# A change to a kernel

A Trainium2 kernel in raw Bass. Each change is traced through the code before it is run; then its result is given, and at the end why.

## The inputs

From the reference program:

~~~python
D_MODEL = 1024
BATCH = 1
SEQ = 512
DEPTH = 1
HEAD_DIM = 64
SCALE = HEAD_DIM ** -0.5
EPS = 1e-6
NEG = -1e30
DIL_PAIRS = ((128, 1), (512, 4), (2048, 16))
N_DIL_GROUPS = len(DIL_PAIRS)
HEADS_A = 8
WIDTH_A = N_DIL_GROUPS * HEADS_A * HEAD_DIM
OUT_A = HEADS_A * HEAD_DIM
ROT_DIM_A = HEAD_DIM // 4
THETA_PARTIAL = 500000.0
HEADS_B_Q = 8
HEADS_B_KV = 2
WIDTH_B_Q = HEADS_B_Q * HEAD_DIM
WIDTH_B_KV = HEADS_B_KV * HEAD_DIM
OUT_B = WIDTH_B_Q
Q_BLOCK = 128
GRID_W = 64
THETA_AXIAL = 10000.0
N_BRANCHES = 2
IN_COLS = 3 * WIDTH_A + WIDTH_B_Q + 2 * WIDTH_B_KV + N_BRANCHES * D_MODEL
N_EXPERTS = 32
TOP_K = 4
D_FF = 1024
SWIGLU_LIMIT = 7.0
SWIGLU_ALPHA = 1.702
EXPERT_BLOCK = 128
DEPTH_2 = 2
CHUNK = 64
NEG_INF = -1e30
N_BRANCH = 3
BR_WIDTH = 512
SGU_BLOCK = 128
SGU_GROUPS = 8
SGU_GROUP_DIM = BR_WIDTH // SGU_GROUPS
MLA_HEADS = 8
MLA_NOPE = 64
MLA_ROPE = 32
MLA_V = 64
MLA_QK = MLA_NOPE + MLA_ROPE
MLA_Q_RANK = 256
MLA_KV_RANK = 128
ROPE_BASE = 10000.0
def setup_inputs(seed=0):
    out = dict(first_inputs(seed))
    for name, value in second_inputs(seed + 1).items():
        if name != "x":
            out[name + "_2"] = value
    return out
def setup_inputs(seed=0):
    import zlib
    import numpy as np
    out = dict(_drawn_inputs(seed))
    spreads = {}
    factors = {'b_gate': 6.055,
     'kn_a': 4.745,
     'qn_b': 3.036,
     'b_gate_up': 3.193,
     'b_down': 3.562,
     'sgu_ln_b_2': 5.314,
     'mla_q_norm_g_2': 5.081,
     'mla_kv_norm_g_2': 3.425}
    for name, (base, spread) in spreads.items():
        noise = np.random.default_rng([zlib.crc32(name.encode()), seed]).standard_normal(out[name].shape)
        drawn = base * np.exp(spread * noise) if base else spread * noise
        out[name] = __import__('jax').numpy.asarray(drawn.astype(out[name].dtype))
    for name, factor in factors.items():
        out[name] = (out[name] * factor).astype(out[name].dtype)
    return out
~~~

## The kernel

This version passes the check below. Parts that the changes do not touch are left out, as marked.

~~~python
from contextlib import ExitStack
import numpy as np
import concourse.bass as bass
from concourse import mybir
P = 128
S = 512
TT = S // P
D = 1024
E = 64
EPS = 1e-6
NEG = -1e30
ATT_SCALE = E ** -0.5
DILATIONS = ((128, 1), (512, 4), (2048, 16))
GRID_W = 64
NE, TOPK = 32, 4
LIMIT, ALPHA = 7.0, 1.702
BS = 96
LPE = -(-S // BS)
WAYS = 1 << 14
PART = -(-WAYS // BS)
MAXBLK = S * TOPK // BS + NE
# ... lines 22 to 24 left out
I32 = mybir.dt.int32
U32 = mybir.dt.uint32
# ... lines 27 to 58 left out
        ("ident", np.eye(P)), ("ropeA_c", tiled(ca)), ("ropeA_s", tiled(sa)),
# ... lines 60 to 64 left out
        ("iota_p", np.tile(np.arange(P) * PART, (P, 1))), ("slot1", tiled(np.arange(S * TOPK)) + 1),
# ... lines 66 to 80 left out
def build(nc, A, out):
    ctx = ExitStack()
    with ctx:
        consts = constant_parts()
# ... lines 85 to 91 stand in the diff
        for n, a in consts:
            CO[n] = off
            off += a.shape[1]
# ... lines 95 to 97 left out
        MASKA = off
        MW = TT * WIDE
        off += MW // 2
        SC = off
        PTS = SC + 3072
        QST = PTS + 1536
        SM = QST + 1536
        GROW = SM + 1024
        BIG = GROW + 1536
        LB = BIG + 6144
        POST = MASKA
        def v(o, n, p=P, p0=0):
            return AR[p0:p0 + p, o:o + n]
        def v2(o, a, b, p=P, p0=0):
            return AR[p0:p0 + p, o:o + a * b].rearrange("p (a b) -> p a b", a=a)
# ... lines 113 to 116 left out
        ident = v(CO["ident"], P)
        x3 = v2(X, TT, D)
        hT = v2(HT, 8, S)
        Wh = [v2(W, 4, 512), v2(W + 2048, 4, 512)]
        names = ("ident_in x0_in x1_in x2_in x3_in x_nat x_done post_in gains_in const_in mask_in grow_in norm_sq norm_ms norm_sd norm_h tr tr_free "
                 "w0_in w1_in w0_free wb0_in wb1_in mm ev qk_sq qk_ms qk_sd qk_ready "
                 "biased qk sm p_rdy normed pt_rdy pt_free pv o_done "
# ... lines 124 to 138 stand in the diff
            return count + BASE
        def apart(eng, count):
            if not isinstance(count, int):
                eng.sem_inc(SEM["seen"])
        V, AC, G, PE = nc.vector, nc.scalar, nc.gpsimd, nc.tensor
        ENG = {"pe": PE, "act": AC, "dve": V, "pool": G}
        def fence(who, eng, c):
            ENG[who].drain().then_inc(SEM[who + "_done"], 1)
            for other in ("pe", "act", "dve", "pool"):
                if other != who:
                    eng.wait_ge(SEM[other + "_done"], c.of("fence") + 1)
                    apart(eng, c.of("fence") + 1)
            c["fence"] = c.of("fence") + 1
        def sp_after(sp, c):
            for other in ("pe", "act", "dve", "pool"):
                sp.wait_ge(SEM[other + "_done"], c.of("fence"))
                apart(sp, c.of("fence"))
        class Stage:
            def __init__(self, counts, sp=None, pe=None, act=None, dve=None, pool=None, lead=None, fenced=True):
                self.counts = counts
                self.fenced = fenced
                self.lead = lead
                self.of_sp, self.of_pe, self.of_act, self.of_dve, self.of_pool = sp, pe, act, dve, pool
            def done(self, c):
                c.step(self.counts)
            def sp(self, sp, c):
                if self.fenced:
                    c["fence"] = c.of("fence") + 1
                if self.of_sp:
                    self.of_sp(sp, c)
                self.done(c)
            def pe(self, pe, c):
                if self.fenced:
                    fence("pe", pe, c)
                if self.of_pe:
                    self.of_pe(pe, c)
                self.done(c)
            def act(self, act, c):
                if self.fenced:
                    fence("act", act, c)
                if self.of_act:
                    self.of_act(act, c)
                self.done(c)
            def dve(self, dve, c):
                if self.fenced:
                    fence("dve", dve, c)
                if self.of_dve:
                    self.of_dve(dve, c)
                self.done(c)
            def pool(self, pool, c):
                if self.fenced:
                    fence("pool", pool, c)
                if self.of_pool:
                    self.of_pool(pool, c)
                self.done(c)
# ... lines 194 to 203 left out
        def tr_out(eng, who, c, k, dst, cnt, m=P):
            eng.wait_ge(SEM["tr"], up(c.of("tr") + k + 1))
# ... lines 206 to 209 left out
            if who == "act":
                AC.activation(dst, src, ACT.Copy).then_inc(SEM["tr_free"], 1)
            else:
                V.tensor_copy(dst, src).then_inc(SEM["tr_free"], 1)
        def dense_sp(sp, c, k, src, plain=0, quartered=0, done=None):
            D_, F = c.of("D") + plain, c.of("F") + quartered
            M = c.of("M") + (plain if done is None else done)
            for h in range(2):
# ... lines 218 to 226 left out
                sp.dma_start(dst, s_).then_inc(SEM["w0_in" if h == 0 else "w1_in"], 16)
        def dense_pe(pe, c, k, lhsT, kt, ncols, before=None, moving=None, early=None):
            T, L = c.of("T") + k, c.of("L") + k
            for h in range(2):
                pe.wait_ge(SEM["w0_in" if h == 0 else "w1_in"], 16 * L + 16)
# ... lines 232 to 257 left out
        class Quarters:
# ... lines 259 to 277 left out
            def mix(self, dve, c, f, n=512, some=(0, 1, 2, 3)):
                L, F, w = c.of("L") + f, c.of("F") + f, n // 2
                for i in some:
                    name, x, y, last_use = (("T1", "B12", "B11", 3), ("T2", "B22", "T1", 4),
                                            ("T3", "B22", "B12", 6), ("T4", "B21", "T2", 7))[i]
                    dve.wait_ge(SEM["w0_in" if i == 0 else "w1_in"], 16 * L + 16)
# ... lines 284 to 327 left out
            def act(self, act, c, k, f, i, n=512, across=False):
                T, F, w = c.of("T") + k, c.of("F") + f, 256 if across else n // 2
                bank, after, read = ((0, 1, 3), (2, 3, 1), (0, 4, 2), (0, 6, 0))[i]
# ... lines 331 to 333 left out
            def dve(self, dve, c, k, f, i, dst, n=512, across=False):
# ... lines 335 to 341 left out
                bank, after, put = ((1, 2, 1), (2, 5, 3), (None, 6, 4), (3, 7, 4))[i]
# ... lines 343 to 353 left out
        NORM = {"norm_sq": 4, "norm_ms": 4, "norm_sd": 4, "norm_h": 4, "grow": 1, "tr": 8}
        class Norm:
# ... lines 356 to 378 left out
            def scale(self, dve, c, tt):
# ... lines 380 to 397 left out
        def first_norm():
            def act_(act, c):
# ... lines 400 to 406 left out
            def dve_(dve, c):
# ... lines 408 to 417 left out
        def rotate(dst, src, tc, ts, nh, nb, half, paired=False):
# ... lines 419 to 436 left out
        def qk_tile(k, cfg, prev, next_n=512):
# ... lines 438 to 456 left out
            def act_(act, c):
# ... lines 458 to 494 left out
            def dve_(dve, c):
                for tt in range(TT):
# ... lines 497 to 516 left out
                    nb, half, tc, ts = cfg["rope"]
# ... lines 518 to 548 left out
        def constants():
            def sp_(sp, c):
                for tt in range(TT):
                    sp.dma_start(x3[:, tt], A["x"][0].rearrange("(u r) d -> r u d", r=4)[tt]).then_inc(SEM[f"x{tt}_in"], 16)
                norm_mix.lead(sp, c)
                sp.dma_start(v(CON, P), A["consts"][:, 0:P]).then_inc(SEM["ident_in"], 16)
                heads_1.lead(sp, c)
                sp.dma_start(v(CON + P, NCONST - P), A["consts"][:, P:NCONST]).then_inc(SEM["const_in"], 16)
                sp.dma_start(v(GAINS, 512), A["qk_gains"].partition_broadcast(P)).then_inc(SEM["gains_in"], 16)
                sp.dma_start(v(MASKA, MW // 2).bitcast(BF16), A["masks"]).then_inc(SEM["mask_in"], 16)
            return Stage({}, sp=sp_)
        def project_first():
# ... lines 561 to 601 left out
            def sp_(sp, c):
                sp.wait_ge(SEM["norm_h"], up(4))
                sp.dma_start(x3, A["x"][0].rearrange("(t p) d -> p t d", p=P)).then_inc(SEM["x_nat"], 16)
                for i in range(1, 6):
                    dense_sp(sp, c.inside(i, QKC), 0, lambda h: rows(w_in, 8, h, i * 512, 512))
                dense_sp(sp, c, 6, lambda h: rows(w_in, 8, h, 4608, 512), quartered=6)
                dense_sp(sp, c, 7, lambda h: rows(w_in, 8, h, 5120, 256), quartered=7)
                for i in range(3):
                    dense_sp(sp, c, 8 + i, lambda h: rows(w_in, 8, h, i * 512 + 3072, 512), plain=i, quartered=8)
# ... lines 611 to 614 left out
        def attention(a):
# ... lines 616 to 618 left out
            tiles_of = [a["W"](i) // P for i in range(TT)]
# ... lines 620 to 696 left out
            def act_(act, c):
# ... lines 698 to 718 left out
            def dve_(dve, c):
# ... lines 720 to 732 left out
                    V.tensor_scalar(stat(0, u, 0, 2), stat(2, u, 0, 2), -a["scale"], None, ALU.mult).then_inc(SEM["sm"], 1)
# ... lines 734 to 798 left out
        def transpose_stage(items):
# ... lines 800 to 813 left out
            def dve_(dve, c):
# ... lines 815 to 826 left out
        def merge_stage(base, WB, GS, nbr, yT, w_branch, w_gate, gate_bias, gb_at, Q, early=None):
# ... lines 828 to 844 left out
            def sp_(sp, c0):
                sp_after(sp, c0)
                sp.dma_start(v(gb_at, nbr * D), gate_bias(c0).partition_broadcast(P)).then_inc(SEM["gb_in"], 16)
                for n in range(0, 2):
                    c = c0.inside(n, KC)
                    for b in range(nbr):
                        if n or b > over:
                            dense_sp(sp, c, b, gate_weights(c0, n, b), quartered=of_gates(n, b), done=-n * nbr)
                        if n or b >= over:
                            sp.wait_ge(SEM["mm"], up(4 * (c.of("M") + b)))
                            branch_weights(sp, c0, n, b)
# ... lines 856 to 886 left out
            def act_(act, c0):
                for n in range(0, 2):
                    c = c0.inside(n, KC)
                    for b in range(nbr):
                        def sig(tt):
                            act.wait_ge(SEM["sig_in"], up(c.of("sig") + 4 * b + tt + 1))
                            g = v(gate_at(n, b, tt), 512)
                            AC.activation(g, g, ACT.Sigmoid).then_inc(SEM["sig_out"], 1)
# ... lines 895 to 917 left out
            def dve_(dve, c0):
# ... lines 919 to 924 left out
                dve.wait_ge(SEM["gb_in"], 16 * c0.of("gb") + 16)
                for n in range(0, 2):
                    c = c0.inside(n, KC)
                    for b in range(nbr):
                        def result(i):
                            Q(c).dve(dve, c, b + of_gates(n, b), of_gates(n, b), i, v2(GS, TT, 512))
                        def logits(tt):
                            g = v(GS + 512 * tt, 512)
                            V.tensor_tensor(g, g, v(gb_at + b * D + n * 512, 512), ALU.add).then_inc(SEM["sig_in"], 1)
# ... lines 934 to 962 left out
        def out_products(mT, turn_last, w_out):
            def lead(sp, c0):
                dense_sp(sp, c0, 0, lambda h: rows(w_out(c0), 8, h, 0, 512))
            def sp_(sp, c0):
                dense_sp(sp, c0, 1, lambda h: rows(w_out(c0), 8, h, 512, 512), plain=1)
# ... lines 968 to 976 left out
        def out_stage(mT, turn_last, w_out):
            lead, sp0, pe0 = out_products(mT, turn_last, w_out)
            def sp_(sp, c):
                sp0(sp, c)
# ... lines 981 to 986 stand in the diff
            def dve_(dve, c0):
                dve.wait_ge(SEM["x_nat"], 16)
# ... lines 989 to 996 left out
            def act_(act, c):
# ... lines 998 to 1003 left out
            def pe_(pe, c):
# ... lines 1005 to 1013 left out
                pe.wait_ge(SEM["slot_in"], 48)
# ... lines 1015 to 1018 left out
                norm_ffn.turn(pe, c, 3)
                logits(2)
# ... lines 1021 to 1042 stand in the diff
            G.indirect_dma_start(out=v(XG, D), out_offset=None, in_=H2D,
                                 in_offset=bass.IndirectOffsetOnAxis(ap=v(TOK, 1).bitcast(U32), axis=0),
                                 bounds_check=S - 1, oob_is_err=False).then_inc(SEM["gathered"], 16)
        def router_stage():
# ... lines 1047 to 1053 left out
            Gm = v2(R + 1536, TT, NE)
            addrf = v(R + 1664, 16)
            addr = v(R + 1696, 16).bitcast(I32)
            at_b = v(R + 1776, 16).bitcast(I32)
            row_f, blk_f = v(R + 1808, 16), v(R + 1824, 16)
# ... lines 1059 to 1070 stand in the diff
                PE.matmul(PS[:, 1, 0:128], v(CO["before"], P), v(NOM + NE, 128), start=False, stop=True, skip_group_check=True)
                for q in range(3):
                    last = PE.matmul(PS[:, 1, 64 + NE * q:160], v(CO["ones"], P), v(NOM + NE, 96 - NE * q), start=False, stop=True,
                                     skip_group_check=True)
# ... lines 1075 to 1086 stand in the diff
                    last = PE.matmul(PS[:, 0, 0:LISTS], rows_at[:, a_], slots[:, a_].rearrange("p b e -> p (b e)"),
                                     start=(a_ == 0), stop=(a_ == 15))
                last.then_inc(SEM["listed"], 1)
                pe.wait_ge(SEM["column_rdy"], up(1))
# ... lines 1091 to 1107 stand in the diff
                    V.tensor_tensor(lg[:, tt], PS[:, tt, 0:NE], brow, ALU.add)
                    V.drain()
                    V.max(mx[:, tt], lg[:, tt])
# ... lines 1111 to 1123 left out
                V.tensor_reduce(v(R + 1800, 4), e4, AX.X, ALU.add)
                V.drain()
                V.reciprocal(v(R + 1800, 4), v(R + 1800, 4))
                V.drain()
# ... lines 1128 to 1133 stand in the diff
                dve.wait_ge(SEM["pos_mm"], up(1))
                V.tensor_scalar(posd, PS[:, 1, 0:TT * NE].rearrange("p (t e) -> p t e", t=TT), float(PART), None, ALU.mult)
                V.drain()
# ... lines 1137 to 1150 left out
                    V.scalar_tensor_tensor(v(R + 1856 + 16 * b, 16), blk_f, float(b), v(CO["slot1"], 16), ALU.is_equal, ALU.mult)
# ... lines 1152 to 1154 left out
                for tt in range(TT):
                    V.tensor_tensor(rows_at[:, 4 * tt:4 * tt + 4], v(CO["iota_p"], P).unsqueeze(1).to_broadcast([P, 4, P]),
                                    row_f[:, 4 * tt:4 * tt + 4].unsqueeze(2).to_broadcast([P, 4, P]), ALU.is_equal)
                    V.drain().then_inc(SEM["addr_rdy"], 1)
                cnt, nb, cum = v(TAB, NE), v(TAB + 32, NE), v(TAB + 64, NE)
# ... lines 1160 to 1164 left out
                of, few, row = v(FOUND + 4, 1), v(FOUND + 5, 1), v(FOUND + 6, 1)
                V.tensor_copy(cnt, PS[:, 1, 128:160])
                V.tensor_scalar(row, v(CO["slot1"], 1), -1.0, 0.25, ALU.add, ALU.mult)
# ... lines 1168 to 1201 left out
                V.tensor_copy(v(ALLR, LISTS).bitcast(I32), v(R + 512, LISTS))
                V.drain()
                V.tensor_scalar(v(ALLT, LISTS).bitcast(I32), v(ALLR, LISTS).bitcast(I32), 2, None, ALU.logical_shift_right)
                V.drain()
# ... lines 1206 to 1217 stand in the diff
                G.drain()
                pool.wait_ge(SEM["h2_out"], 16)
                gather(pool, 1)
            return Stage({}, sp=sp_, pe=pe_, act=act_, dve=dve_, pool=pool_, lead=lead, fenced=False)
        GU_, GV_ = HT + 3072, W + 3072
        RSC, BCUR = W + 2561, W + 2564
# ... lines 1224 to 1230 left out
        def expert_stage():
            xg, y = v(XG, D), v(Y_, D)
            xT = v2(XT, 8, P)
            aT = v2(AT_, 8, P)
            rsc, tok = (v(o, 1).bitcast(I32) for o in (RSC, TOK))
            def column(at, col):
# ... lines 1237 to 1251 stand in the diff
                        sp.wait_ge(SEM["ch_free"], up(free))
# ... lines 1253 to 1261 stand in the diff
                    pe.wait_ge(SEM["gathered"], 16 * n)
                    apart(pe, 16 * n)
                    for q in range(8):
                        last = PE.transpose(PS[:, 4 + q // 4, (q % 4) * P:(q % 4 + 1) * P], xg[:, q * P:(q + 1) * P], ident)
# ... lines 1266 to 1278 stand in the diff
                    def products(h, ks):
                        for k in ks:
                            for s in range(2):
                                last = PE.matmul(PS[HB * s:HB * (s + 1), 4 + h], xT[:, k, 0:HB], gate_up(2 * h + s, k),
# ... lines 1283 to 1307 left out
                    def down(more):
                        pe.wait_ge(SEM["y_rdy"], up(j))
                        apart(pe, j)
                        for f in range(8):
                            if f % 2 == 0:
                                arrived(4 + f // 2)
                            if f % 4 == 0:
                                pe.wait_ge(SEM["act_rdy"], up(2 * j + 1 + f // 4))
# ... lines 1316 to 1339 left out
                        gather_T(j + 2)
                        down(more)
                    with pe.If(few > 0):
# ... lines 1343 to 1357 stand in the diff
                        apart(act, 2 * j + h + 1)
                        AC.activation(v(SG_, 512), v(GS_, 512), ACT.Sigmoid, scale=ALPHA).then_inc(SEM["sig_g"], 1)
                    def rows_ready():
                        act.wait_ge(SEM["ch_free"], up(12 * j + 24))
                        apart(act, 12 * j + 24)
                        act.wait_ge(SEM["rows_out"], up(j))
                        apart(act, j)
                    def rows_of_block(more):
# ... lines 1366 to 1377 left out
                        if more:
                            for g in range(4):
                                last = AC.activation(v(Y_ + 256 * g, 256, QB, HB), PS[QB * g:QB * (g + 1), 7 - g // 2, 0:256], ACT.Copy)
                        last.then_inc(SEM["y_rdy"], 1)
                    with act.If(few > 0):
# ... lines 1383 to 1405 stand in the diff
                            return v(BCUR + o + 4 * h, 4).unsqueeze(2).to_broadcast([P, 4, P])
                        dve.wait_ge(SEM["gu_rdy"], up(2 * j + h + 1))
                        apart(dve, 2 * j + h + 1)
# ... lines 1409 to 1415 left out
                        V.scalar_tensor_tensor(v(US_, 512), v(US_, 512), 1.0, v(GS_, 512), ALU.add, ALU.mult)
                        V.drain()
                        dve.wait_ge(SEM["sig_g"], up(2 * j + h + 1))
# ... lines 1419 to 1474 stand in the diff
                        norm_pre.scale(dve, c, tt - 1)
                norm_pre.mean(dve, c, TT - 1)
                norm_pre.scale(dve, c, TT - 1)
            def act_(act, c):
                for tt in range(TT):
                    norm_pre.square(act, c, tt)
                    norm_pre.root(act, c, tt)
# ... lines 1482 to 1488 stand in the diff
                    sp.wait_ge(SEM["x_done"], up(8 + tt + 1))
                    sp.dma_start(out[0, tt * P:(tt + 1) * P], x3[:, tt]).then_inc(SEM["x_out"], 16)
                sp.wait_ge(SEM["x_out"], 64)
# ... lines 1492 to 1498 left out
        def fast_hT(k0, cols, across=(), normed=False):
            def lead(sp, c):
                dense_sp(sp, c, k0, lambda h: rows(w2(c), 8, h, *cols[0]))
            def sp_(sp, c, some=None):
                for k in some or range(1, len(cols)):
                    dense_sp(sp, c, k0 + k, lambda h: rows(w2(c), 8, h, *cols[k]), quartered=k)
# ... lines 1505 to 1507 left out
            def act_(act, c, k, *parts):
                for i in parts:
                    q2(c).act(act, c, k, k, i, cols[k][1], k in across)
            def dve_(dve, c, k, dst, *parts):
# ... lines 1512 to 1516 left out
        def sgu_stage():
# ... lines 1518 to 1520 left out
            def sp_(sp, c):
                sp.wait_ge(SEM["norm_h"], up(c.of("norm_h")))
                l = c.of("layer")
                sp.dma_start(v(POST, D), A["post_g_2"][bass.ds(l, 1)].rearrange("o w -> (o w)").partition_broadcast(P)).then_inc(
                    SEM["post_in"], 16)
                if l == 0:
                    norm_pre.lead(sp, c)
                sp.dma_start(v2(WS, 8, P), A["sgu_w_T"][bass.ds(l, 1)].rearrange("o s g t -> s (o g) t")).then_inc(SEM["ws_in"], 16)
                sp.dma_start(v(ROW, 1024), A["sgu_ln"][bass.ds(l, 1)].rearrange("o w -> (o w)").partition_broadcast(P)).then_inc(SEM["ws_in"], 16)
                sp.dma_start(v(SM + 32, 8), A["sgu_b_T"][bass.ds(l, 1)].rearrange("o t g -> t (o g)")).then_inc(SEM["ws_in"], 16)
                sp0(sp, c)
# ... lines 1532 to 1539 left out
            def act_(act, c):
# ... lines 1541 to 1553 left out
                AC.activation(st[:, 4:8], st[:, 4:8], ACT.Sqrt).then_inc(SEM["ln_sd"], 1)
# ... lines 1555 to 1561 left out
            def dve_(dve, c):
# ... lines 1563 to 1611 left out
        def latent_stages():
# ... lines 1613 to 1617 left out
            def sp_(sp, c):
                sp_after(sp, c)
                sp.dma_start(v2(UQ, 2, 768), uq(c).rearrange("(k p) n -> p k n", p=P)).then_inc(SEM["mla_in"], 16)
                sp.dma_start(v(UKV, 1024), ukv(c)).then_inc(SEM["mla_in"], 16)
                sp.dma_start(v(LROW, 384), A["mla_norms"][bass.ds(c.of("layer"), 1)].rearrange("o w -> (o w)").partition_broadcast(P)).then_inc(
                    SEM["bdown_in"], 16)
                sp0(sp, c)
            def act_(act, c):
# ... lines 1626 to 1635 left out
                AC.activation(st, st, ACT.Sqrt).then_inc(SEM["lat_sd"], 1)
# ... lines 1637 to 1647 left out
            def dve_(dve, c):
# ... lines 1649 to 1767 left out
        def chunk_stages():
            c0s = 1952 + 512
            lead, sp0, pe_, act0, dve0 = fast_hT(0, [(c0s, 512), (c0s + 512, 512), (c0s + 1024, 512)], across=(0, 1))
            def sp_(sp, c):
                sp_after(sp, c)
                rows_of(sp, c, (0,))
                sp0(sp, c, (1,))
                rows_of(sp, c, (1,))
                src = w2(c).rearrange("(k p) n -> p k n", p=P)[:, :, bass.ds(4512, 512)]
                sp.dma_start(v2(GATE_W, 8, 512), src).then_inc(SEM["fill_w"], 16)
                sp.dma_start(v(GATE_B, 512), A["gate_b_2"][bass.ds(c.of("layer"), 1)].rearrange("o w -> (o w)")[0:512].partition_broadcast(P)).then_inc(
                    SEM["fill_w"], 16)
                sp0(sp, c, (2,))
            def act_(act, c):
                act0(act, c, 0, 0, 1, 2)
                for tt in range(TT):
                    AC.activation(v(SC + 512 * tt, 512), v(YC + 512 * tt, 512), ACT.Sigmoid).then_inc(SEM["z_sig"], 1)
# ... lines 1785 to 1787 left out
            def dve_(dve, c):
# ... lines 1789 to 1804 left out
            def biases(pool, c0, pairs=(2, 3)):
                for p in pairs:
# ... lines 1807 to 1813 left out
                    G.drain()
                    for s in range(2):
                        G.memset(v(bias_at(p, s) + 448, 64, 64), NEG)
                    G.drain().then_inc(SEM["biased"], 1)
# ... lines 1818 to 1832 left out
            gate_fill = {"tiles": (0, 1, 2, 3), "units": ((0, 3), (4, 7), (8, 11), (12, 15)), "counts": {"fw": 2},
                         "ready": lambda pe, c: pe.wait_ge(SEM["fill_w"], 16 * c.of("fw") + 32),
# ... lines 1835 to 1842 left out
        def out_post_stage(mT, turn_last, w_out, YO):
# ... lines 1844 to 1847 left out
            def sp_(sp, c):
                products_sp(sp, c)
            def act_(act, c):
                more = c.of("layer") == 0
                for n in range(2):
                    for tt in range(TT):
# ... lines 1854 to 1856 left out
                        if n:
                            act.wait_ge(SEM["post_ms"], up(c.of("post_ms") + tt + 1))
                            AC.activation(st[:, tt:tt + 1], st[:, tt:tt + 1], ACT.Sqrt).then_inc(SEM["post_sd"], 1)
# ... lines 1860 to 1866 left out
            def dve_(dve, c):
                more = c.of("layer") == 0
                dve.wait_ge(SEM["post_in"], 16 * c.of("layer") + 16)
                for n in range(2):
                    for tt in range(TT):
                        s_ = st[:, tt:tt + 1]
                        dve.wait_ge(SEM["post_sq"], up(c.of("post_sq") + 4 * n + tt + 1))
                        if n:
                            V.tensor_tensor(s_, sq[:, tt:tt + 1], sq[:, 4 + tt:5 + tt], ALU.add)
                            V.drain()
                            V.tensor_scalar(s_, s_, 1.0 / D, EPS, ALU.mult, ALU.add).then_inc(SEM["post_ms"], 1)
                        V.tensor_tensor(yo[:, tt, n * 512:(n + 1) * 512], PS[:, tt], v(POST + 512 * n, 512), ALU.mult).then_inc(SEM["ev"], 1)
                        if n:
# ... lines 1880 to 1882 left out
                            V.scalar_tensor_tensor(x3[:, tt], yo[:, tt], s_, x3[:, tt], ALU.mult, ALU.add).then_inc(SEM["x_done"], 1)
# ... lines 1884 to 1888 left out
        norm_mix = Norm(lambda c: A["norm_mix_g"], lambda c: BIG, lambda act, c, tt: act.wait_ge(SEM[f"x{tt}_in"], 16))
        norm_ffn = Norm(lambda c: A["norm_ffn_g"], lambda c: BIG, lambda act, c, tt: act.wait_ge(SEM["ev"], up(unit(c, 1, tt))))
# ... lines 1891 to 1920 left out
        block = ctx.enter_context(nc.Block())
        @block.sync
        def _(sp):
# ... lines 1924 to 1933 left out
            out_1.lead(sp, c)
            out_1.sp(sp, c)
# ... lines 1936 to 1942 stand in the diff
                gating.sp(sp, cl)
                latents.lead(sp, cl)
# ... lines 1945 to 2092 left out
def kernel(**inputs):
# ... lines 2094 to 2097 left out
    A = {k: nc.dram_tensor(f"in_{k}", a.shape, mybir.dt.from_np(a.dtype), kind="ExternalInput").ap() for k, a in m.items()}
# ... lines 2099 to 2102 left out
~~~

## The check

Each version is built for the chip and then run in the instruction-level simulator with its race detector on. The run must end, and the outputs must be finite and agree with the reference within bounds. A version can fail by a data race, a semaphore race, a deadlock, NaN or inf, wrong values, a read of memory that it has not written, or a refusal by the build. The simulator fills memory that was never written with NaN and refuses most reads of bytes that still belong to an earlier tile. The race detector takes semaphore waits and drains, with what follows from them, as order. Queue order serves between TensorE's matmuls and transposes, except in the row-tile case below; on another engine it does not order a compute instruction's write after an earlier compute instruction's read, whatever the distance. It also counts as data races, when nothing orders them, two engines on one PSUM bank and 32-partition quadrant, reads included; two matmuls from different row tiles of one tiling mode into one bank and quadrant; and two Pool instructions in which different Q7 cores both read or both write the same 16 partitions, the cores being counted from each operand's start partition. A wait on an engine's compute instruction covers its earlier compute instructions. Most reads of SBUF or PSUM bytes last written under another tensor's name are refused, padding included.

## Change 1, to the kernel above

~~~diff
--- before.py
+++ after.py
@@ -85,7 +85,7 @@
         AR = ctx.enter_context(nc.sbuf_tensor("arena", [P, 53200], F32))
         PS = ctx.enter_context(nc.psum_tensor("banks", [P, 8, 512], F32))
         H2D = nc.dram_tensor("h2_rows", [S, D], F32, kind="Internal").ap()
-        YD = nc.dram_tensor("expert_rows", [S * TOPK, D], F32, kind="Internal").ap()
+        XD = nc.dram_tensor("x_sums", [S, D], F32, kind="Internal").ap()
         X, HT, W, CON = 0, 4096, 8192, 12288
         off = CON
         CO = {}
@@ -124,15 +124,16 @@
                  "gb_in sig_in sig_out applied "
                  "h2_out logit_mm top_rdy top_exp sel_rdy pos_mm addr_rdy listed gathered gmat_rdy table_rdy "
                  "slot_in ch0 ch1 ch2 ch3 ch4 ch5 ch6 ch7 ch_free xt xt_free gu_rdy gu_out act_g sig_g act_rdy rows_out "
-                 "y_rdy rsc_rdy tok_rdy scattered all_out bdown_in comb0 comb1 comb2 comb3 gt_rdy bias_added fin_mm x_out "
+                 "y_rdy rsc_rdy tok_rdy scattered all_out bdown_in comb0 comb1 comb2 comb3 gt_rdy x_out "
                  "column_rdy gt_mm row_mm ws_in ws_rdy sgu_mm sgu_seen mla_in raised_mm raised_ev sgu_in ln_sd lat_ms lat_sd lat_rdy "
                  "bias_rows0 bias_rows1 seen post_sq post_ms post_sd "
                  "part_mm part_out mixed_w mixed_h v_sum lat_sq z_sig "
+                 "sums_in gate_rows gates_listed gates_out sel_made comb_mm "
                  "fill_w fill_mm z_out "
                  "pe_done act_done dve_done pool_done").split()
         SEM = {n: ctx.enter_context(nc.semaphore(n)) for n in names}
         BASE = 16
-        FROM_ZERO = set("fill_w ident_in mla_in x0_in x1_in x2_in x3_in x_nat post_in gains_in const_in mask_in grow_in w0_in w1_in wb0_in wb1_in h2_out gb_in gathered slot_in ch0 ch1 ch2 "
+        FROM_ZERO = set("sums_in fill_w ident_in mla_in x0_in x1_in x2_in x3_in x_nat post_in gains_in const_in mask_in grow_in w0_in w1_in wb0_in wb1_in h2_out gb_in gathered slot_in ch0 ch1 ch2 "
                         "ch3 ch4 ch5 ch6 ch7 scattered bdown_in comb0 comb1 comb2 comb3 x_out ws_in bias_rows0 "
                         "bias_rows1 seen pe_done act_done dve_done pool_done".split())
         def up(count):
@@ -981,6 +982,7 @@
                 sp.wait_ge(SEM["mm"], up(made(c, 1, TT - 1)))
                 for u in range(1, 8):
                     weights_in(sp, u, lambda w, i: w[0, i])
+                sp.dma_start(v(Y_, D, NE, BS), A["b_down"]).then_inc(SEM["bdown_in"], 16)
                 sp.wait_ge(SEM["norm_h"], up(c.of("norm_h") + 4))
                 sp.dma_start(H2D.rearrange("(t p) d -> p t d", p=P), norm_ffn.hb(c)).then_inc(SEM["h2_out"], 16)
                 sp.wait_ge(SEM["h2_out"], 16)
@@ -1021,22 +1023,19 @@
                 logits(3)
             return Stage({"T": 2, "L": 2, "M": 2, "D": 2, **NORM}, sp=sp_, pe=pe_, dve=dve_, act=act_, lead=lead, fenced=False)
         R = SC
-        GATES, GT, BT = R + 2560, R + 2624, R + 3200
+        GATES, BT = R + 2560, R + 3200
         WR = R + 3712
         TAB = QST
         FOUND = TAB + 224 + NE * LPE
-        XG, XT, AT_, Y_, GS_, US_, SG_ = HT, HT + 1024, HT + 2048, W, W + 1024, W + 1536, W + 2048
+        XG, XT, AT_, GS_, US_, SG_ = HT, HT + 1024, HT + 2048, W + 1024, W + 1536, W + 2048
+        Y_, SEL, GLIST, TOKF = (BIG + 24576 + o for o in (0, 1024, 1536, 1792))
+        SUMS = (4, 6, 0, 2)
         LISTS = LPE * NE
-        BD = MASKA
         ALLR, ALLT, TOK = W + 2640, W + 2640 + LPE * NE, W + 2600
-        BE, BCOL, FEW, NBLK = SM + 64, SM + 128, SM + 192, SM + 256
+        BE, BCOL, FEW, LAST = SM + 64, SM + 128, SM + 192, SM + 256
         def weights_in(sp, u, of):
             to, src = (v(BIG + 4096 * u, 4096), of(A["w_up"], u)) if u < 4 else (v(BIG + 2048 * (u + 4), 2048), of(A["w_down"], u - 4))
             sp.dma_start(to, src).then_inc(SEM[f"ch{u}"], 16)
-        def down_biases(tt, bank):
-            for n in range(2):
-                last = PE.matmul(PS[:, bank + n], v(GT + tt * P, P, NE), v(BD + n * 512, 512, NE), start=True, stop=True)
-            last.then_inc(SEM["fin_mm"], 1)
         def gather(pool, n):
             pool.wait_ge(SEM["tok_rdy"], up(n))
             apart(pool, n)
@@ -1059,12 +1058,13 @@
             rows_at = v2(W, 16, P)
             slots = v3(HT + 1024, 16, LPE, NE)
             brow = v(R + 1728, NE)
+            gate_rows = v2(MASKA, 16, BS)
+            per_slot = v(R + 2576, 16)
             gates = v2(GATES, TT, 4)
             def lead(sp, c):
                 sp.dma_start(v2(WR, 8, NE), A["w_router"].rearrange("(k p) e -> p k e", p=P)).then_inc(SEM["slot_in"], 16)
                 sp.dma_start(brow, A["b_router"].partition_broadcast(P)).then_inc(SEM["slot_in"], 16)
                 sp.dma_start(v(BT, 512), A["b_gate_up_T"]).then_inc(SEM["slot_in"], 16)
-                sp.dma_start(v(BD, D, NE), A["b_down"]).then_inc(SEM["bdown_in"], 16)
             def pe_(pe, c):
                 pe.wait_ge(SEM["sel_rdy"], up(1))
                 PE.matmul(PS[:, 1, 0:160], v(CO["ones"], P), v(NOM, 160), start=True, stop=True)
@@ -1075,12 +1075,8 @@
                 last.then_inc(SEM["pos_mm"], 1)
                 pe.wait_ge(SEM["gmat_rdy"], up(1))
                 for tt in range(TT):
-                    last = PE.transpose(PS[0:NE, 3, tt * P:(tt + 1) * P], Gm[:, tt], ident)
+                    last = PE.matmul(PS[BS:P, 3, tt * P:(tt + 1) * P], Gm[:, tt], ident, start=True, stop=True, tile_position=(0, BS))
                 last.then_inc(SEM["gt_mm"], 1)
-                pe.wait_ge(SEM["gt_rdy"], up(1))
-                pe.wait_ge(SEM["bdown_in"], 16)
-                down_biases(0, 4)
-                down_biases(1, 6)
                 for a_ in range(16):
                     if a_ % 4 == 0:
                         pe.wait_ge(SEM["addr_rdy"], up(a_ // 4 + 1))
@@ -1091,17 +1087,26 @@
                 for q, col in enumerate((FOUND, FOUND + 4, FOUND + 5)):
                     last = PE.matmul(PS[0:1, 1, 64 * q:64 * q + 64], v(col, 1), ident[:, 0:64], start=True, stop=True)
                 last.then_inc(SEM["row_mm"], 1)
-                down_biases(2, 2)
-                pe.wait_ge(SEM["table_rdy"], up(1))
-                down_biases(3, 0)
+                for a_ in range(16):
+                    if a_ % 4 == 0:
+                        pe.wait_ge(SEM["gate_rows"], up(a_ // 4 + 1))
+                    last = PE.matmul(PS[0:BS, 2, 0:LISTS], gate_rows[:, a_], slots[:, a_].rearrange("p b e -> p (b e)"),
+                                     start=(a_ == 0), stop=(a_ == 15))
+                last.then_inc(SEM["gates_listed"], 1)
             def act_(act, c):
                 act.wait_ge(SEM["top_rdy"], up(1))
                 AC.activation(e4, e4, ACT.Exp).then_inc(SEM["top_exp"], 1)
                 act.wait_ge(SEM["gt_mm"], up(1))
-                AC.activation(v(GT, S, NE), PS[0:NE, 3], ACT.Copy).then_inc(SEM["gt_rdy"], 1)
+                AC.activation(v(SEL, S, NE, BS), PS[BS:P, 3], ACT.Copy).then_inc(SEM["gt_rdy"], 1)
+                for tt in range(TT):
+                    act.wait_ge(SEM["addr_rdy"], up(tt + 1))
+                    for a_ in range(4 * tt, 4 * tt + 4):
+                        last = AC.activation(gate_rows[:, a_], rows_at[:, a_, 0:BS], ACT.Copy, scale=per_slot[:, a_:a_ + 1])
+                    last.then_inc(SEM["gate_rows"], 1)
             def dve_(dve, c):
                 dve.wait_ge(SEM["slot_in"], 48)
                 V.memset(v(NOM, NE), 0.0)
+                V.reciprocal(v(R + 2592, 16), v(CO["slot1"], 16))
                 oh4 = v3(R + 256, TT, 4, NE)
                 for tt in range(TT):
                     dve.wait_ge(SEM["logit_mm"], up(tt + 1))
@@ -1128,6 +1133,7 @@
                 V.tensor_tensor(gates, e4, v(R + 1800, 4).unsqueeze(2).to_broadcast([P, TT, 4]), ALU.mult)
                 V.drain()
                 V.tensor_tensor(tmp, oh, v(GATES, 16).unsqueeze(2).to_broadcast([P, 16, NE]), ALU.mult)
+                V.tensor_tensor(per_slot, v(GATES, 16), v(R + 2592, 16), ALU.mult)
                 V.drain()
                 V.tensor_reduce(Gm, v3(R + 896, TT, 4, NE).rearrange("p t k e -> p t e k"), AX.X, ALU.add)
                 V.drain().then_inc(SEM["gmat_rdy"], 1)
@@ -1206,12 +1212,16 @@
                 V.tensor_copy(v(TOK, 1).bitcast(I32), v(ALLT, 1).bitcast(I32)).then_inc(SEM["tok_rdy"], 1)
                 dve.wait_ge(SEM["row_mm"], up(1))
                 V.tensor_copy(v(BE, 192, 1).bitcast(I32), PS[0:1, 1, 0:192])
-                V.tensor_copy(v(NBLK, 1, 1).bitcast(I32), cum[0:1, NE - 1:NE])
+                V.tensor_scalar(v(LAST, 1, 1).bitcast(I32), cum[0:1, NE - 1:NE], -1.0, None, ALU.add)
                 V.drain().then_inc(SEM["table_rdy"], 1)
+                dve.wait_ge(SEM["gates_listed"], up(1))
+                V.tensor_copy(v(GLIST, LISTS, BS), PS[0:BS, 2, 0:LISTS])
+                V.drain().then_inc(SEM["gates_out"], 1)
             def sp_(sp, c):
                 sp.wait_ge(SEM["tr"], up(c.of("tr")))
                 for u in range(0, 1):
                     weights_in(sp, u, lambda w, i: w[0, i])
+                sp.dma_start(XD.rearrange("(t p) d -> p t d", p=P), x3).then_inc(SEM["sums_in"], 16)
             def pool_(pool, c):
                 pool.wait_ge(SEM["logit_mm"], up(4))
                 G.memset(v(XG, D), 0.0)
@@ -1237,15 +1247,15 @@
                 return AR[:, bass.ds(col + at, 1)].bitcast(I32)
             J = MAXBLK + 2
             HB, QB = P // 2, P // 4
-            def nblocks(eng):
-                return eng.value_load(v(NBLK, 1, 1).bitcast(I32), min_val=1, max_val=MAXBLK)
+            def last_block(eng):
+                return eng.value_load(v(LAST, 1, 1).bitcast(I32), min_val=NE - 1, max_val=MAXBLK - 1)
             def entry(eng, at, j, hi):
                 return eng.value_load(AR[0:1, bass.ds(j + at, 1)].bitcast(I32), min_val=0, max_val=hi)
             def sp_(sp, c):
                 sp.wait_ge(SEM["table_rdy"], up(1))
                 norm_pre.lead(sp, c)
-                nb = nblocks(sp)
-                with sp.Fori(1, nb) as j:
+                final = last_block(sp)
+                with sp.Fori(1, final + 1) as j:
                     e = entry(sp, BE, j, NE - 1)
                     for u in range(8):
                         free = 12 * j + (2 * u + 2 if u < 4 else u + 5)
@@ -1253,9 +1263,15 @@
                         apart(sp, free)
                         weights_in(sp, u, lambda w, i: w[bass.ds(e, 1), i].rearrange("o p n -> p (o n)"))
                 sp.wait_ge(SEM["all_out"], up(1))
+                for tt in range(TT):
+                    sp.dma_start(x3[:, tt], XD[tt * P:(tt + 1) * P, :]).then_inc(SEM[f"comb{tt}"], 16)
+                sp.wait_ge(SEM["act_rdy"], up(2 * final + 2))
+                apart(sp, 2 * final + 2)
+                sp.wait_ge(SEM["gathered"], 16 * final + 32)
+                apart(sp, 16 * final + 32)
             def pe_(pe, c):
                 pe.wait_ge(SEM["table_rdy"], up(1))
-                nb = nblocks(pe)
+                final = last_block(pe)
                 for _ in range(12):
                     PE.nop().then_inc(SEM["ch_free"], 1)
                 def gather_T(n, free=0):
@@ -1266,13 +1282,13 @@
                         if q == 0 and free:
                             last.then_inc(SEM["ch_free"], free)
                     last.then_inc(SEM["xt"], 1)
-                pe.wait_ge(SEM["bias_added"], up(2))
                 gather_T(1)
-                pe.wait_ge(SEM["bias_added"], up(4))
-                with pe.Fori(0, nb) as j:
+                pe.wait_ge(SEM["gt_rdy"], up(1))
+                pe.wait_ge(SEM["gates_out"], up(1))
+                with pe.Fori(0, final + 1) as j:
+                    few = entry(pe, FEW, j, 1)
                     pe.wait_ge(SEM["xt_free"], up(j + 1))
                     apart(pe, j + 1)
-                    few = entry(pe, FEW, j, 1)
                     def arrived(q):
                         pe.wait_ge(SEM[f"ch{q}"], 16 * j + 16)
                         apart(pe, 16 * j + 16)
@@ -1343,15 +1359,24 @@
                         rows_of_block(False)
                     with pe.Else():
                         rows_of_block(True)
+                pe.wait_ge(SEM["y_rdy"], up(final + 1))
+                apart(pe, final + 1)
+                pe.wait_ge(SEM["bdown_in"], 16)
+                pe.wait_ge(SEM["sel_made"], up(1))
+                for tt in range(TT):
+                    for n in range(2):
+                        last = PE.matmul(PS[:, SUMS[tt] + n], v(SEL + P * tt, P), v(Y_ + 512 * n, 512), start=True, stop=True)
+                    last.then_inc(SEM["comb_mm"], 1)
             def act_(act, c):
                 act.wait_ge(SEM["table_rdy"], up(1))
-                nb = nblocks(act)
+                final = last_block(act)
                 def copy_T(n):
                     act.wait_ge(SEM["xt"], up(n))
                     apart(act, n)
                     AC.activation(v(XT, D), PS[:, 4:6].rearrange("p a b -> p (a b)"), ACT.Copy).then_inc(SEM["xt_free"], 1)
+                act.wait_ge(SEM["gates_listed"], up(1))
                 copy_T(1)
-                with act.Fori(0, nb) as j:
+                with act.Fori(0, final + 1) as j:
                     few = entry(act, FEW, j, 1)
                     def gate(h):
                         act.wait_ge(SEM["act_g"], up(2 * j + h + 1))
@@ -1383,23 +1408,34 @@
                         rows_of_block(False)
                     with act.Else():
                         rows_of_block(True)
+                AC.activation(v(SM + 320, 1), ident[:, 0:1], ACT.Sqrt)
             def dve_(dve, c):
-                nb = nblocks(dve)
-                for tt in range(TT):
-                    dve.wait_ge(SEM["fin_mm"], up(tt + 1))
-                    V.tensor_tensor(x3[:, tt], x3[:, tt], PS[:, (4, 6, 2, 0)[tt]:(4, 6, 2, 0)[tt] + 2].rearrange("p a b -> p (a b)"),
-                                    ALU.add).then_inc(SEM["bias_added"], 1)
+                final = last_block(dve)
                 dve.wait_ge(SEM["gathered"], 16)
                 V.tensor_copy(tok, column(ALLT, entry(dve, BCOL, 1, LISTS - 1))).then_inc(SEM["tok_rdy"], 1)
-                with dve.Fori(0, nb) as j:
+                here_last = entry(dve, BCOL, final, LISTS - 1)
+                V.tensor_copy(v(TOKF, 1, BS), column(ALLT, here_last)[0:BS])
+                V.tensor_copy(v(TOKF + 5, 1, BS), AR[0:BS, bass.ds(here_last + GLIST, 1)])
+                V.drain()
+                for tt in range(TT):
+                    V.tensor_scalar(v(TOKF + 1 + tt, 1, BS), v(TOKF, 1, BS), float(PART), float(-P * PART * tt), ALU.mult, ALU.add)
+                V.drain()
+                for tt in range(TT):
+                    last = V.tensor_scalar(v(SEL + P * tt, P, BS), v(CO["iota_p"], P, BS), v(TOKF + 1 + tt, 1, BS), v(TOKF + 5, 1, BS),
+                                           ALU.is_equal, ALU.mult)
+                last.then_inc(SEM["sel_made"], 1)
+                def block(j, ends):
                     e = entry(dve, BE, j, NE - 1)
-                    here = entry(dve, BCOL, j, LISTS - 1)
-                    after = entry(dve, BCOL, j + 2, LISTS - 1)
                     V.tensor_copy(v(BCUR, 16), dyn(BT + e * 16, 16))
-                    dve.wait_ge(SEM["gathered"], 16 * j + 32)
-                    apart(dve, 16 * j + 32)
-                    V.tensor_copy(tok, column(ALLT, after))
-                    V.drain().then_inc(SEM["tok_rdy"], 1)
+                    if ends:
+                        V.drain()
+                    else:
+                        here = entry(dve, BCOL, j, LISTS - 1)
+                        after = entry(dve, BCOL, j + 2, LISTS - 1)
+                        dve.wait_ge(SEM["gathered"], 16 * j + 32)
+                        apart(dve, 16 * j + 32)
+                        V.tensor_copy(tok, column(ALLT, after))
+                        V.drain().then_inc(SEM["tok_rdy"], 1)
                     for h in range(2):
                         g, u, s_ = v2(GS_, 4, P), v2(US_, 4, P), v2(SG_, 4, P)
                         def bias(o):
@@ -1419,56 +1455,55 @@
                         apart(dve, 2 * j + h + 1)
                         V.tensor_tensor(v(AT_ + 512 * h, 512), v(US_, 512), v(SG_, 512), ALU.mult)
                         V.drain().then_inc(SEM["act_rdy"], 1)
-                    dve.wait_ge(SEM["rows_out"], up(j))
-                    apart(dve, j)
-                    V.tensor_copy(rsc, column(ALLR, here)).then_inc(SEM["rsc_rdy"], 1)
+                    if not ends:
+                        dve.wait_ge(SEM["rows_out"], up(j))
+                        apart(dve, j)
+                        V.tensor_copy(rsc, column(ALLT, here))
+                        dve.wait_ge(SEM["y_rdy"], up(j + 1))
+                        apart(dve, j + 1)
+                        V.tensor_scalar(v(Y_, D, BS), v(Y_, D, BS), AR[0:BS, bass.ds(here + GLIST, 1)], None, ALU.mult)
+                        V.drain().then_inc(SEM["rsc_rdy"], 1)
+                with dve.Fori(0, final) as j:
+                    block(j, False)
+                block(final, True)
             def pool_(pool, c):
                 pool.wait_ge(SEM["table_rdy"], up(1))
-                G.memset(y, 0.0)
+                G.memset(v(Y_, D, BS), 0.0)
                 G.drain()
-                nb = nblocks(pool)
+                final = last_block(pool)
                 def next_rows(n):
                     pool.wait_ge(SEM["xt"], up(n - 1))
                     apart(pool, n - 1)
                     gather(pool, n)
                 def scatter(n):
-                    pool.wait_ge(SEM["y_rdy"], up(n))
-                    apart(pool, n)
                     pool.wait_ge(SEM["rsc_rdy"], up(n))
                     apart(pool, n)
-                    G.indirect_dma_start(out=YD, out_offset=bass.IndirectOffsetOnAxis(ap=rsc.bitcast(U32), axis=0),
-                                         in_=y, in_offset=None,
-                                         bounds_check=S * TOPK - 1, oob_is_err=False).then_inc(SEM["scattered"], 16)
+                    G.indirect_dma_start(out=XD, out_offset=bass.IndirectOffsetOnAxis(ap=rsc.bitcast(U32), axis=0),
+                                         in_=y, in_offset=None, bounds_check=S - 1, oob_is_err=False,
+                                         compute_op=ALU.add).then_inc(SEM["scattered"], 16)
                 def scatter_over(n):
                     pool.wait_ge(SEM["scattered"], 16 * n)
                     apart(pool, 16 * n)
                     pool.sem_inc(SEM["rows_out"])
                 next_rows(2)
                 next_rows(3)
+                pool.wait_ge(SEM["sums_in"], 16)
                 scatter(1)
-                with pool.Fori(1, nb) as j:
+                with pool.Fori(1, final) as j:
                     next_rows(j + 3)
                     scatter_over(j)
                     scatter(j + 1)
-                scatter_over(nb)
+                scatter_over(final)
                 pool.sem_inc(SEM["all_out"])
-                pool.wait_ge(SEM["gathered"], nb * 16 + 32)
-                apart(pool, nb * 16 + 32)
+                pool.wait_ge(SEM["gathered"], final * 16 + 32)
+                apart(pool, final * 16 + 32)
             return Stage({}, sp=sp_, pe=pe_, act=act_, dve=dve_, pool=pool_, fenced=False)
         def combine_stage():
-            def sp_(sp, c):
-                for tt in range(TT):
-                    sp.dma_start(v(BIG + 4096 * tt, 4096),
-                                 YD[tt * 512:(tt + 1) * 512, :].rearrange("(p k) d -> p (k d)", k=4)).then_inc(
-                                     SEM[f"comb{tt}"], 16)
             def dve_(dve, c):
                 for tt in range(TT):
                     dve.wait_ge(SEM[f"comb{tt}"], 16)
-                    for k in range(4):
-                        last = V.scalar_tensor_tensor(x3[:, tt], v(BIG + 4096 * tt + D * k, D), v(GATES + 4 * tt + k, 1),
-                                                      x3[:, tt], ALU.mult, ALU.add)
-                        if k < 3:
-                            V.drain()
+                    dve.wait_ge(SEM["comb_mm"], up(tt + 1))
+                    last = V.tensor_tensor(x3[:, tt], x3[:, tt], PS[:, SUMS[tt]:SUMS[tt] + 2].rearrange("p a b -> p (a b)"), ALU.add)
                     last.then_inc(SEM["x_done"], 1)
                     if tt:
                         norm_pre.mean(dve, c, tt - 1)
@@ -1482,7 +1517,7 @@
                     if tt:
                         norm_pre.copy(act, c, tt - 1)
                 norm_pre.copy(act, c, TT - 1)
-            return Stage(NORM, sp=sp_, dve=dve_, act=act_)
+            return Stage(NORM, dve=dve_, act=act_, fenced=False)
         def output_stage():
             def sp_(sp, c):
                 for tt in range(TT):
@@ -1936,7 +1971,6 @@
             route.sp(sp, c)
             experts.sp(sp, c)
             combine.sp(sp, c)
-            sp_after(sp, c)
             gating.lead(sp, c)
             for layer in range(0, 2):
                 cl = c.inside(layer, per_layer)
~~~

### Trace

1. Hunks in order.
 - DRAM `YD` becomes `XD` [512, 1024].
 - Semaphores: `fin_mm` and `bias_added` go; `sums_in`, `gate_rows`, `gates_listed`, `gates_out`, `sel_made`, `comb_mm` come, with `sums_in` counted from zero.
 - `out_stage`'s SP loads `b_down` into `v(Y_, D, NE, BS)`, partitions 96..127.
 - Layout: `Y_`, `SEL`, `GLIST`, `TOKF` move to BIG+24576; `LAST` replaces `NBLK`; `down_biases` goes.
 - Router: a column-tiled matmul into PS[96:128, 3]; `gate_rows` at MASKA; a gate list in bank 2; the x3 to `XD` DMA.
 - Expert: loops by `final`; DVE scales `Y_`; Pool scatters with add into `XD`; the last block goes through PE into all eight banks.
 - Combine: reads x3 from `XD` plus PSUM, unfenced; one `sp_after` goes.

2. Space. Weights end at BIG + 2048*11 + 2048 = BIG+24576, so `Y_` starts just past them. `SEL` takes +1024..1535, `GLIST` +1536..1727, `TOKF` +1792..1797: disjoint. NCONST and WIDE are left out, so neither the arena total nor the 1536 columns of `gate_rows` at MASKA can be closed from the print.

3. Gate list values. `per_slot` = gate/slot1, at R+2576..2591; the reciprocal is at R+2592..2607; `GATES` ends at R+2576. `slots` carries slot1, so the matmul gives gate/slot1*slot1 = gate, and 0 for pads. DVE drains into `gmat_rdy`, PE raises `gt_mm`, ACT waits on it before reading `per_slot`. LPE = 6, LISTS = 192, which fits bank 2.

4. Are `slots` and `rows_at` overwritten too soon? `slots` covers HT+1024..4095, over XT and AT_. ACT's `copy_T(1)` now follows `act.wait_ge(SEM["gates_listed"], up(1))`, so PE has read them. `rows_at` is read by ACT before `gate_rows`, and GS_/US_ are written only after `gu_rdy`, behind PE's wait. Closed.

5. Router PSUM. PE writes PS[96:128, 3] with 32 stationary columns at column 96, matching the output's start partition. ACT copies at the same partitions into `SEL`. Before the expert loop PE waits `gt_rdy` and `gates_out`, so banks 3 and 2 are read out; bank 1 is covered by `table_rdy`. Bank 4 loses its `bias_added` wait, but its bias product is gone too.

6. Counts, with final = 31 as an example. `tok_rdy`: 1 (router) + 1 + 31 = 33. Gathers: 1, 2, 3, then j+3 for j = 1..30, up to 33. `gathered` = 528 = 16*31+32, as SP and Pool wait. PE's last `gather_T(33)` waits 528: met. Scatters: 1, then 2..31; `rows_out` reaches 31, which ACT needs for block 31. `rsc_rdy` is raised for j = 0..30, 31 times. All agree.

7. Does DVE's new `y_rdy` wait close a cycle? Block 0: DVE needs `gathered` 32, from gather 2, issued by Pool after its memset and before scatter 1. PE then forms the rows, ACT raises `y_rdy`, DVE scales and raises `rsc_rdy`, Pool scatters. A middle block, j = 10: gather 12 is issued at Pool's j = 9, before `scatter_over(9)`. No wait points forward.

8. Is the memset ordered before ACT's first `Y_` write? Pool drains, then issues gather 2; DVE waits for 32 in block 0, then `act_rdy`, PE, ACT. Closed for partitions 0..95.

9. Scatter operands. The list turns into tokens by a shift of 2; tokens within one expert's block are distinct, which an accumulating scatter requires by the Trainium skill's DMA page. Successive scatters are separated by `scatter_over`, so no two accumulates are in flight. The base rows are in place through `pool.wait_ge(SEM["sums_in"], 16)`.

10. Source side of that scatter: `in_=y`, with `y = v(Y_, D)`, which is all 128 partitions. Partitions 96..127 are written by `sp.dma_start(v(Y_, D, NE, BS), A["b_down"]).then_inc(SEM["bdown_in"], 16)`. Which wait lies between that DMA and the first scatter? Pool waits `logit_mm`, `h2_out`, `tok_rdy`, `table_rdy`, `xt`, `sums_in`, `rsc_rdy`: none is `bdown_in`. The router's PE wait on `bdown_in` is deleted, and the new one stands after `pe.wait_ge(SEM["y_rdy"], up(final + 1))`, behind every scatter.

11. Could `h2_out` or `sums_in`, raised by later DMAs on SP, cover it? The Trainium skill's DMA page says completion is not FIFO per issuing engine and that the completion semaphore is the only order. So likely no. In the old code Pool itself set all 128 partitions of `y`; the narrowing to `G.memset(v(Y_, D, BS), 0.0)` left the upper 32 to an unawaited DMA.

12. Do those rows count as read? Their list entries should be out of bounds, so no row lands in `XD`, but the instruction names the bytes as its source. The values are harmless; the access pair likely remains unordered. Only a detector that drops skipped rows, or orders one queue's DMAs, would miss it.

13. Last block. `TOKF` times 171, less 21888*tt, equals `iota_p` for the right token; 511*171 = 87381 is exact in fp32. Pads carry gate 0, and stale `Y_` rows are finite. PE waits `bdown_in`, `sel_made`, `y_rdy`; `SEL`'s upper rows came with `gt_rdy`. Tokens and bias sum correctly.

14. Unfenced combine. DVE waits `comb{tt}` and `comb_mm`; x3's reload follows `all_out`, which follows `sums_in`. SP's added waits on `act_rdy` 2*final+2 and on `gathered` protect W before `gating.lead`. DVE frees banks 4..7 (tt 0 and 1) before tile 0 is scaled; the transposes' banks are left out.

15. Weighing. Values, counts and waits agree elsewhere. The met fault is step 10: the `b_down` write of `Y_[96:128]` against the first scatter's read, present on every schedule and reported at scatter 1. The forecast is a data race, with doubt over whether skipped source rows are recorded.

Verdict before the run: it fails with a data race (chance of passing: 45 in 100).

### Result

The version passed the check. It also gave the right result on a Trainium2 chip.

## Why change 1 passed

A near version failed with a data race:

~~~text
RaceCondition: Single-core race (core 0)
READ(arena) without proper synchronization with prior op WRITE(arena) which is DVE instruction #1370, but this READ is only synchronized with DVE instructions through #1369.
Prior Instruction I-12072 : DVE TensorCopy out=[dt.float32@arena_set+10756:[[53200, 128], [1, 16]]] in=[dt.float32@arena_set:R[DVE_tmp_12079][[53200, 128], [1, 16]]] 
Current Instruction I-12087 : DVE TensorTensor out=[dt.float32@arena_set+9216:[[53200, 128], [1, 512]]] in=[dt.float32@banks_set:[[4096, 128], [1, 512]], dt.float32@arena_set+10756:[[53200, 128], [1, 4], [0, 128]]] op=AluOpType.add 
~~~

From that version to this one:

~~~diff
--- before.py
+++ after.py
@@ -1059,5 +1059,5 @@
             slots = v3(HT + 1024, 16, LPE, NE)
             brow = v(R + 1728, NE)
-            gate_rows = v2(PTS, 16, BS)
+            gate_rows = v2(MASKA, 16, BS)
             per_slot = v(R + 2576, 16)
             gates = v2(GATES, TT, 4)
@@ -1428,5 +1428,7 @@
                     e = entry(dve, BE, j, NE - 1)
                     V.tensor_copy(v(BCUR, 16), dyn(BT + e * 16, 16))
-                    if not ends:
+                    if ends:
+                        V.drain()
+                    else:
                         here = entry(dve, BCOL, j, LISTS - 1)
                         after = entry(dve, BCOL, j + 2, LISTS - 1)
~~~

The easiest place to break was the last expert block, peeled out as `block(final, True)`. DVE writes the current biases with `V.tensor_copy(v(BCUR, 16), dyn(BT + e * 16, 16))`, and the half loop reads them back through `v(BCUR + o + 4 * h, 4)`. In the looped blocks, `V.drain().then_inc(SEM["tok_rdy"], 1)` stands between the two. The last block skips that branch and its drain; `if ends:` / `V.drain()` restores it.

The near version lacked those lines. Its message names the pair: write at 10756 and read at 10756. `BCUR` is W+2564 = 8192+2564 = 10756, and the output 9216 is `GS_` = W+1024. The read was synchronized only through #1369, the write being #1370. The wait on `gu_rdy` between them is PE's signal and does not cover DVE's own copy.

The deciding rule comes from the check: waits and drains give order. The Vector page of the Trainium skill agrees that without a semaphore a same-engine read after write can be stale on trn2, and names short operands. What the near version would do on a chip is not run. The version here passed in the simulator and gave the right result on the chip.

The trace in hindsight. Step 13, "Last block", went through `TOKF`, gates and pads but never quoted `V.tensor_copy(v(BCUR, 16), dyn(BT + e * 16, 16))` or asked what drains it when `ends` is true. The diff prints both branches, so that check was open.

The forecast rested on steps 10 to 12. They rightly saw that Pool never waits on `bdown_in`, and this version still has that. They assumed the detector would count `Y_` partitions 96 to 127 as unordered reads; the pass shows no report. Step 12 itself expected those rows' indices to be out of bounds. Step 11 also ruled by the DMA page alone, although the `b_down` load precedes the SP DMAs that raise `h2_out` and `sums_in`, both awaited by Pool. Which of the two applied is not shown. On the chip, FIFO completion is still not promised.

Step 3's "= gate" holds only up to fp32 rounding, since it goes through a reciprocal.

To carry over. When the last trip of a loop is peeled and skips a branch, check whether a drain in that branch also ordered an earlier write on the same engine before a later read, and whether the peeled trip has its own.
